# A change to a kernel

A Trainium2 kernel in raw Bass. Each change is traced through the code before it is run; then its result is given, and at the end why.

## The inputs

From the reference program:

~~~python
D_MODEL = 1024
BATCH = 1
SEQ = 512
DEPTH = 1
CHUNK = 64
POOL_WIDTH = 1024
POOL_WINDOWS = (2, 4, 8, 16)
POOL_GROUPS = len(POOL_WINDOWS)
POOL_GROUP_WIDTH = POOL_WIDTH // POOL_GROUPS
HGRN_WIDTH = 1024
HGRN_EXPAND = 128
HGRN_HEADS = HGRN_WIDTH // HGRN_EXPAND
HGRN_HEAD_V = HGRN_WIDTH // HGRN_HEADS
MIX_WIDTH = POOL_WIDTH + HGRN_WIDTH
IN_WIDTH = 2 * POOL_WIDTH + 4 * HGRN_WIDTH
EPS = 1e-6
GRID_W = 64
CTX_LEN = 256
D_MIX = D_MODEL
C_CONV = D_MIX // 2
CONV_K = 31
N_HEADS = 8
QK_NOPE = 64
QK_ROPE = 32
V_DIM = 64
Q_LORA = 384
KV_LORA = 256
D_FF = 2816
FFN_K = 3
Q_BLOCK = 128
ROPE_THETA = 10000.0
LN_EPS = 1e-5
ALPHA = (2 * DEPTH) ** 0.25
BETA = (8 * DEPTH) ** -0.25
D_IN = 2 * C_CONV + Q_LORA + KV_LORA + QK_ROPE
SOFTMAX_SCALE = (QK_NOPE + QK_ROPE) ** -0.5
_drawn_inputs = setup_inputs
def setup_inputs(seed=0):
    out = dict(first_inputs(seed))
    for name, value in second_inputs(seed + 1).items():
        if name != "x":
            out[name + "_2"] = value
    return out
def setup_inputs(seed=0):
    import zlib
    import numpy as np
    out = dict(_drawn_inputs(seed))
    spreads = {}
    factors = {'ada_b': 4.357,
     'pool_scale': 5.366,
     'hgrn_norm_w': 4.186,
     'norm_post_w': 3.524,
     'ctx_2': 7.958,
     'b_ada_2': 3.485,
     'conv_dw_b_2': 8.0,
     'conv_ln_g_2': 7.4,
     'conv_ln_b_2': 40.026,
     'q_norm_g_2': 8.0,
     'kv_norm_g_2': 8.0,
     'b_o_2': 5.389,
     'ln1_b_2': 2.683,
     'ffn_dw_b_2': 8.0,
     'b_down_2': 5.698,
     'ln2_b_2': 2.823}
    for name, (base, spread) in spreads.items():
        noise = np.random.default_rng([zlib.crc32(name.encode()), seed]).standard_normal(out[name].shape)
        drawn = base * np.exp(spread * noise) if base else spread * noise
        out[name] = __import__('jax').numpy.asarray(drawn.astype(out[name].dtype))
    for name, factor in factors.items():
        out[name] = (out[name] * factor).astype(out[name].dtype)
    return out
~~~

## The kernel

This version passes the check below. Parts that the changes do not touch are left out, as marked.

~~~python
import numpy as np
from contextlib import ExitStack
import concourse.bass as bass
from concourse import mybir
F32 = mybir.dt.float32
F32R = mybir.dt.float32r
U8 = mybir.dt.uint8
ALU = mybir.AluOpType
ACTF = mybir.ActivationFunctionType
AX = mybir.AxisListType
MUL, ADD, SUB = ALU.mult, ALU.add, ALU.subtract
S = 512
# ... lines 13 to 106 left out
    def then_inc(self, sem, *names, by=1):
        sem.n += by
        for name in names:
            if self.ins is None:
                assert name not in sem.at, name
                sem.at[name] = sem.n
            assert sem.at[name] == sem.n, name
        if self.ins is not None:
            self.ins.then_inc(sem.handle, by)
        return self
class Eng:
    def __init__(self, e):
        self.e, self.seen = e, {}
    def wait_ge(self, sem, name=None):
        if self.e is None:
            return
        if isinstance(sem, tuple):
            if name is not None:
                having = [z for z in sem if name in z.at]
                assert having, name
                for z in having:
                    self.wait_ge(z, name)
            return
        value = sem.n if name is None else sem.at[name]
        if self.seen.get(id(sem), 0) < value:
            self.e.wait_ge(sem.handle, value)
            self.seen[id(sem)] = value
# ... lines 134 to 153 left out
    def copy(self, o, i):
        return self.act(o, i, ACTF.Copy)
# ... lines 156 to 166 left out
    def cp(self, o, i):
        return self.put(lambda e: e.tensor_copy(o, i))
# ... lines 169 to 191 left out
    def of(self, name):
        return self.bufs[self.no.get(name, 0)]
# ... lines 194 to 240 left out
class Sems:
    def __init__(self, nc, ctx):
# ... lines 243 to 252 left out
        self.p_sm = sem("p_sm")
        self.a_w, self.v_w = sem("a_w"), sem("v_w")
        self.a_ev, self.v_ev = sem("a_ev"), sem("v_ev")
        self.a_ax, self.v_ax = sem("a_ax"), sem("v_ax")
# ... lines 257 to 263 left out
def vars_of(sems):
    out = []
    for z in (sems.par, sems.idn, sems.msk, sems.cs, sems.c, sems.x, sems.ctx, sems.crow, sems.out, sems.vec, sems.row, sems.raw, sems.early, sems.p_blk, sems.p_sm,
              sems.a_w, sems.v_w, sems.a_ev, sems.v_ev, sems.a_ax, sems.v_ax, sems.a_h, sems.v_h, sems.v_ada,
# ... lines 268 to 274 left out
def build_in(nc, ctx, A, out, consts, masks):
    def sb(name, shape, dt=F32, c=ctx):
        return c.enter_context(nc.sbuf_tensor(name, shape, dt))
    S_ = Sems(nc, ctx)
    EV, AX = (S_.a_ev, S_.v_ev), (S_.a_ax, S_.v_ax, S_.v_s)
# ... lines 280 to 296 left out
    main, aux = Banks(bank[0:4]), Banks(bank[4:8])
# ... lines 298 to 333 left out
    AT = sb("AT", [128, S], F32, c1)
# ... lines 335 to 345 left out
    U = [Q0[:, :], XR[0], XR[1], XR[2], XR[3], E0[:, :], KDT[:, :], AT[:, :]]
# ... lines 347 to 350 left out
    G1R = [AT[:, :], KDT[:, :]]
# ... lines 352 to 434 left out
    def y_bank(i, h):
        return main.of(("y", i, h)) if ("y", i, h) in main.no else aux.of(("y", i, h))
    def oy_bank(i, h):
        return main.of(("oy", i, h)) if h == 0 else aux.of(("oy", i, h))
    def tr_bank(q):
        return (main.of(q), S_.a_ev) if q in main.no else (aux.of(q), S_.a_ax)
# ... lines 441 to 471 left out
    def sp_prog(e):
# ... lines 473 to 489 left out
        for n in range(len(LAY)):
            fetch(n)
            if n == to_x2:
                sp.wait_ge(S_.v_ax, ("dg", 7))
# ... lines 494 to 506 left out
    def pool_prog(e):
# ... lines 508 to 510 left out
        def clear(h):
            g.wait_ge(*((S_.p_sm, ("kv", h - 1)) if h else (S_.v_h, ("h", 3))))
            g.memset(AT[:, :], 0.0).then_inc(S_.g_s, ("at0", h))
# ... lines 514 to 525 left out
        def hgrn(h, step):
# ... lines 527 to 535 left out
            elif step == 15:
                sc = sct(h % 2)
                g.wait_ge(S_.v_s, ("st", h))
                power(sc[:, 4:8], sc[:, 0:4], 4, ("pow", h))
# ... lines 540 to 546 left out
        for step in range(-8, 0):
# ... lines 548 to 552 left out
        def pool_adds(p, m):
            u, src = UP[0], UP[0]
            was = ("d", p, 0) if m else ("d", p + 1, 1) if p < 3 else None
            g.wait_ge(S_.a_ev, ("u", p, m))
# ... lines 557 to 559 left out
                d, dst = 1 << i, UP[1 + i % 2]
                if i:
                    g.wait_ge(S_.g_s)
                op = g.tt(dst[:, 16:], src[:, 16:], src[:, 16 - d:528 - d], ADD)
                op.then_inc(S_.g_s, ("us", p, m) if i == p else ("us", p, m, i))
                src = dst
        def recur(*blocks):
            for nb in blocks:
                for t in range(4):
                    for h, step in heads_at(nb, t):
                        hgrn(h, step)
        recur(32, 33, 34)
        for p in (3, 2, 1, 0):
            for m in range(2):
                if p == 3 and m == 1:
                    recur(35, 36)
                if p == 2 and m == 0:
                    recur(37)
                pool_adds(p, m)
        g.wait_ge(S_.v_s, "cv4")
        power(CST[:, 4:6], CST[:, 2:4], 2, "cpow")
        for c in range(2):
            cs = slice(2 * c, 2 * c + 2)
            g.wait_ge(S_.v_s, ("vy", c))
            power(RY[:, cs], VY[:, cs], 2, ("ry", c))
            g.wait_ge(S_.v_s, ("ex", c))
            power(RR[:, cs], EX[:, cs], 2, ("rr", c))
        g.wait_ge(S_.v_s, ("x1", 3))
        g.memset(VP[:, :, 0:15], 0.0)
        g.memset(VP[:, :, S + 15:S + 30], 0.0).then_inc(S_.g_s, "vp")
        g.wait_ge(S_.v_ax, "rk")
        power(RS[:, 8:14], RS[:, 0:6], 6, "prk")
        g.wait_ge(S_.v_ax, "rq")
        power(sct(0)[:, 4:8], sct(0)[:, 0:4], 4, "prq")
        g.wait_ge(S_.v_h, ("cq", 2))
        g.wait_ge(S_.v_h, ("kr", 2))
        g.memset(VGs[:, :, :, 1, :], 1.0).then_inc(S_.g_s, "vone")
        g.wait_ge(S_.p_sm, ("s", 7, 0))
        for j in (1, 2):
            g.wait_ge(S_.v_cv, ("cv", j))
            g.tt(DG[:, :], DG[:, :] if j > 1 else CV[:, 0, :], CV[:, j, :], ADD).then_inc(S_.g_cv, ("n1", j))
            g.wait_ge(S_.a_cv, ("sq", j))
            g.tt(VP[:, 0, 0:512], VP[:, 0, 0:512], VP[:, j, 0:512], ADD).then_inc(S_.g_cv, ("n2", j))
            g.wait_ge(S_.g_cv)
        g.wait_ge(S_.v_s, "nv")
        power(CNT[:, 8:12], CNT[:, 4:8], 4, "npw")
        for stage, groups in (("o", ((0, 2), (2, 4))), ("f", ((0, 1), (1, 2), (2, 3), (3, 4)))):
            for lo_, hi in groups:
                g.wait_ge(S_.v_s, (stage, "v", lo_))
                power(LR[:, lo_:hi], LV[:, lo_:hi], hi - lo_, (stage, "pow", lo_))
    def act_prog(e):
        a = Eng(e)
        def split(nb):
            if nb >= len(BLOCKS):
                return
            n, at, size = BLOCKS[nb]
            a.wait_ge(raw_sem(n), n)
            if nb >= NW:
                a.wait_ge(S_.p_blk, nb - NW)
            a.copy(WH[nb % NW][:, 0:size], raw_of(n)[:, at:at + size]).then_inc(S_.a_w, nb)
        def after(nb):
            split(nb + NW)
            a.wait_ge(S_.p_blk, nb)
        def hgrn(h, step):
            Vb, Kb, Bb, Qb, Gb = head_bufs(h)
            if step == -6:
                a.wait_ge(S_.p_sm, ("vt", h))
                a.copy(Vb, aux.of(("vt", h))).then_inc(S_.a_ax, ("vt", h))
            if -3 <= step < 4:
                l = step + 4
                half, blk = 1 << (l - 1), 1 << l
                Kv, Qv, Xv = halves_of(l, Kb, QM[h % 2], EW[l - 1])
                if h:
                    a.wait_ge(S_.p_sm, ("sc", h - 1, PIECE[l]))
                a.wait_ge(*((S_.v_s, ("uk", h, l)) if l > 1 else (S_.a_s, ("k", h))))
                a.copy(Xv[:, :, 0:half], Kv[:, :, 0:half]).then_inc(S_.a_s, ("xk", h, l))
                a.wait_ge(S_.v_s, ("uq", h, l))
                a.copy(Xv[:, :, half:blk], Qv[:, :, half:blk]).then_inc(S_.a_s, ("xq", h, l))
            elif step == 6:
                a.wait_ge(S_.p_sm, ("kt", h))
# ... lines 640 to 650 stand in the diff
                    op = a.act(XR[3][:, js(j)], aux.of(("o", h))[:, js(j)], ACTF.Square, acc=sct(h % 2)[:, 8 + j:9 + j])
                op.then_inc(S_.a_s, ("osq", h))
            elif step == 16:
                a.wait_ge(S_.g_s, ("pow", h))
                a.wait_ge(S_.v_h, ("h", 7))
                for j in range(4):
                    op = a.act(XT[:, h, js(j)], aux.of(("o", h))[:, js(j)], ACTF.Identity, scale=sct(h % 2)[:, 4 + j:5 + j])
                op.then_inc(S_.a_ax, ("o", h))
        def recur(nb):
            for t in range(4):
                for h, step in heads_at(nb, t):
                    hgrn(h, step)
        def gates(h):
            Vb, Kb, Bb, Qb, Gb = head_bufs(h)
            a.act(Kb, main.of(("z", h, 1)), ACTF.Sigmoid).then_inc(S_.a_ev, ("z", h, 1))
            a.wait_ge(S_.v_s, "lb")
            a.wait_ge(S_.a_ev, ("z", h, 1))
            a.act(Bb, Kb, ACTF.Identity, bias=LB[:, h:h + 1], scale=OML[:, h:h + 1])
            a.act(Kb, Kb, ACTF.Identity, bias=OML[:, h:h + 1], scale=LT[:, h:h + 1]).then_inc(S_.a_s, ("k", h))
        def head(h, b):
            Vb, Kb, Bb, Qb, Gb = head_bufs(h)
            z = main.of(("z", h, b))
            a.wait_ge(S_.p_blk, 4 * h + b)
            if h > 1:
                a.wait_ge(S_.p_sm, ("qs", h - 2))
            if b == 0:
                a.copy(Vb, z).then_inc(S_.a_ev, ("z", h, b))
            elif b == 1:
                gates(h)
            elif b == 2:
                a.copy(Qb, z).then_inc(S_.a_ev, ("z", h, b))
            else:
                if h > 1:
                    a.wait_ge(S_.v_ax, ("dg", h - 2))
                a.act(Gb, z, ACTF.Silu).then_inc(S_.a_ev, ("z", h, b))
                if h == 0:
                    a.wait_ge(S_.crow, "cr")
                    a.act(ROW["cc"], ROW["cc"], ACTF.Silu)
                    a.act(ROW["c2"], ROW["c2"], ACTF.Silu).then_inc(S_.a_s, "c2")
        a.dma(CR2[0:1, :], A["rows"][0:1, 0:D]).then_inc(S_.c, "c", by=16)
        a.dma(PC[:, :], A["params"][:, :]).then_inc(S_.par, "par", by=16)
        a.dma(IDN[:, :], consts[:, 0:128]).then_inc(S_.idn, "idn", by=16)
        a.wait_ge(S_.par, "par")
        a.wait_ge(S_.v_s, "lt")
        a.act(LT, LT, ACTF.Exp).then_inc(S_.a_s, "lt")
        for c in range(2):
            a.wait_ge(S_.p_sm, ("c", c))
            op = a.act(ROW["c"][:, 512 * c:512 * c + 512], main.of(("z", 0, 2 + c)), ACTF.Silu)
        op.then_inc(S_.a_s, "c")
        for i in (0, 2):
            a.wait_ge(S_.x[i // 2], "x")
            a.act(NORM2[i // 2], XLT[:, i, :], ACTF.Square, scale=2.0 ** -5, acc=sct(0)[:, i:i + 1]).then_inc(S_.a_s, ("xsq", i))
        for i in range(4):
            a.wait_ge(S_.g_s, "xd")
            a.wait_ge(S_.v_s, ("xsq", 3))
            a.act(XLT[:, i, :], XLT[:, i, :], ACTF.Identity, scale=sct(0)[:, 4 + i:5 + i]).then_inc(S_.a_s, ("xs", i))
        def modulated(k):
            a.wait_ge(S_.p_sm, ("xh", k))
            a.wait_ge(S_.v_s, ("a1", k // 2))
            a.act(U[k], aux.of(("xh", k)), ACTF.Identity, bias=M1[:, k:k + 1], scale=A1[:, k:k + 1]).then_inc(S_.a_ax, ("xh", k))
        def h_high(k):
            a.wait_ge(S_.a_ax, ("xh", k))
            a.copy(HH[:, k, :], U[k]).then_inc(S_.a_h, ("h", k))
        modulated(0)
        modulated(1)
        split(0)
        split(1)
        h_high(0)
        h_high(1)
        split(2)
        modulated(2)
        modulated(3)
        split(3)
        h_high(2)
        h_high(3)
        modulated(4)
        h_high(4)
        modulated(5)
        h_high(5)
        a.dma(MK[:, :], masks[:, :]).then_inc(S_.msk, by=16)
# ... lines 731 to 747 left out
        for step in range(-8, 0):
# ... lines 749 to 757 left out
        def mix(kk, src, name, gate=None):
# ... lines 759 to 761 left out
            a.copy(mix_at(kk)[0], src).then_inc(S_.a_h, ("mix", kk))
        def tail(p, m):
# ... lines 764 to 767 left out
            a.copy(DH[:, m, :], src[:, 16:]).then_inc(S_.a_h, ("d", p, m))
        def pool_gate(p, m, nb):
# ... lines 770 to 774 left out
            a.act(GPS[p % 2][:, m, :], main.of(("gp", p, m)), ACTF.Silu).then_inc(S_.a_ev, ("gp", p, m))
        def pool_u(p, m, nb):
# ... lines 777 to 782 left out
            a.copy(UP[0][:, 16:], main.of(("u", p, m))).then_inc(S_.a_ev, ("u", p, m))
        def pool_mix(p, m, nb):
            kk = 2 * p + m
            mix(kk, GPS[p % 2][:, m, :], (S_.v_ev if p else S_.v_ax, ("pm", p, m)), None if kk >= 2 else (S_.p_blk, 53))
            split(nb + NW)
        for h in range(2):
            mix(8 + h, XT[:, h, :], (S_.v_ax, ("dg", h)))
# ... lines 790 to 810 left out
        for h in range(2, 8):
            mix(8 + h, XT[:, h, :], (S_.v_ax, ("dg", h)), (S_.p_blk, 53))
        def y_squares(i, h):
# ... lines 814 to 816 left out
            a.act(XR[3], y_bank(i, h), ACTF.Square, scale=2.0 ** -5, acc=FY2[:, 4 * h + i:4 * h + i + 1])\
                .then_inc(S_.a_ev if ("y", i, h) in main.no else S_.a_ax, ("y", i, h))
            a.act(Q0[:, :], XLT[:, i, hs], ACTF.Square, scale=2.0 ** -5, acc=FE[:, 4 * h + i:4 * h + i + 1])\
                .then_inc(S_.a_st, ("gy2", i, h))
        def h_tile(stage, k, c, bias, scale):
# ... lines 822 to 832 left out
            a.copy(MH[:, k, cs], tscr(k, c)).then_inc(S_.a_h, (stage, k, c))
# ... lines 834 to 838 left out
        def vectors_out(name, n, rows, dst, done):
            a.wait_ge(S_.p_sm, name)
            a.copy(rows[0:8, 0:128 * n], aux.of(name)[0:8, 0:128 * n]).then_inc(S_.a_ax, name)
# ... lines 842 to 883 left out
        def ctx_tile(k):
            name = "hct", k // 2
            a.wait_ge(S_.p_sm, name)
            a.wait_ge(S_.v_s, "sc")
# ... lines 888 to 891 left out
            a.act(tscr(k, 0), (main if k < 6 else aux).of(name)[:, 256 * (k % 2):256 * (k % 2) + 256], ACTF.Identity,
                  bias=MC[:, k:k + 1], scale=SC1C[:, k:k + 1])\
                .then_inc(S_.a_ev if k < 6 else S_.a_ax, ("hctile", k), *[name] * (k % 2))
        def ctx_high(k):
            a.wait_ge(S_.a_ev if k < 6 else S_.a_ax, ("hctile", k))
            a.wait_ge(S_.p_blk, B_OUT + 13)
            a.copy(HCH[:, k, :], tscr(k, 0)).then_inc(S_.a_h, ("hc", k))
# ... lines 899 to 923 left out
        for k in range(8):
            h_tile("h2", k, 1, M2, SC1)
            if k == 3:
                a.wait_ge(S_.p_sm, "kvc")
                a.wait_ge(S_.v_s, ("x1", 3))
                a.copy(CKV[:, :, 0:NCTX], main.of("kvc")[:, :].rearrange("p (m n) -> p m n", m=2)).then_inc(S_.a_ev, "kvc")
        def glu(j, nb):
            a.wait_ge(S_.p_blk, nb + 1)
            a.wait_ge(S_.g_s, "vp")
            a.act(VP[:, j, 15:15 + S], main.of(("u2", j, 1)), ACTF.Sigmoid).then_inc(S_.a_ev, ("u2", j, 1))
# ... lines 934 to 936 left out
        a.copy(CKV[:, 0, NCTX:NKEY], main.of(("kv", 0))).then_inc(S_.a_ev, ("kv", 0))
        a.wait_ge(S_.a_ev)
# ... lines 939 to 944 left out
        a.copy(CKV[:, 1, NCTX:NKEY], main.of(("kv", 1))).then_inc(S_.a_ev, ("kv", 1))
        a.wait_ge(S_.a_ev)
        a.act(PTA[:, NKEY:2 * NKEY], CKV[:, 1, :], ACTF.Square).then_inc(S_.a_s, ("kvq", 1))
        split(80)
        def latent(m):
            split(77 + m + NW)
            a.wait_ge(S_.p_blk, 77 + m)
            a.copy(CQ[:, m, :], main.of(("cq", m))).then_inc(S_.a_ev, ("cq", m))
            a.wait_ge(S_.a_ev)
# ... lines 954 to 959 left out
        for i, (lo, hi) in enumerate(((0, 512), (512, NKEY))):
            for m in range(2):
                a.wait_ge(S_.v_s, ("ckn", i))
                a.copy(CKH[:, m, lo:hi], CKV[:, m, lo:hi]).then_inc(S_.a_h, ("ck", i, m))
        latent(2)
        a.wait_ge(S_.v_s, ("kr", 1))
        a.copy(KR[96:128, :], KR[64:96, :]).then_inc(S_.a_s, "krr")
        a.wait_ge(S_.a_s)
        for i in range(3):
            a.wait_ge(S_.p_blk, 76)
            a.copy(KH[i][64:128, :], KR[64:128, :]).then_inc(S_.a_h, ("kr", i))
# ... lines 971 to 973 left out
        for m in range(3):
            a.wait_ge(S_.v_s, ("cqn", 0))
            a.copy(CH[:, m, :], CQ[:, m, :]).then_inc(S_.a_h, ("cq", m))
# ... lines 977 to 982 left out
        def key_high(h):
            for part, (lo, hi) in enumerate(((NCTX, NKEY), (0, NCTX))):
# ... lines 985 to 987 left out
                z = main.of(("k", h // 2, part))
                op = a.copy(KH[h % 3][0:64, lo:hi], z[64 * (h % 2):64 * (h % 2) + 64, 0:hi - lo])
            op.then_inc(S_.a_h, ("k", h))
        def query_high(h):
            a.wait_ge(S_.v_ev, ("q", h))
            if h > 2:
                a.wait_ge(S_.p_sm, ("s", h - 3, 5))
            a.copy(QH[h % 3], TMPQ[:, :]).then_inc(S_.a_h, ("q", h))
        def value_tiles(g, q):
# ... lines 997 to 1002 left out
            z = main.of(("v", g, q))
            for i in range(2):
                op = a.copy(VGs[:, 2 * q + i, 2 * g:2 * g + 2, 0:3:2, :],
                            z[:, 256 * i:256 * i + 256].rearrange("p (a s n) -> p a s n", a=2, s=2))
            op.then_inc(S_.a_ev, ("v", g, q))
        def maxima(h, j):
            c = 4 * (h % 2) + j
            a.wait_ge(S_.v_ax, ("mx", h, j))
# ... lines 1011 to 1013 left out
        def power_of(h, t):
# ... lines 1015 to 1018 left out
            a.act(PR[s % 3], main.of(("s", h, t)), ACTF.Exp, scale=SCALE).then_inc(S_.a_ev, ("s", h, t))
        def values_out(h):
# ... lines 1021 to 1026 left out
            a.copy(OTS[i][me[0]:me[1], :], z[me[0]:me[1], :])
            a.copy(SU[i][me[0]:me[1], :], z[other[0]:other[1], :]).then_inc(S_.a_ax, ("ov", h))
# ... lines 1029 to 1037 left out
        def pair_high(p):
            a.wait_ge(S_.v_s, ("pair", p))
            a.copy(MH[:, 4 + p, :], OTS[p % 2]).then_inc(S_.a_h, ("m", 4 + p))
# ... lines 1041 to 1101 left out
        for j in range(4):
# ... lines 1103 to 1106 left out
            a.copy(MH[:, j, :], CV[:, j, :]).then_inc(S_.a_h, ("m", j))
# ... lines 1108 to 1132 left out
        for j in range(22):
            ys = [YG[(2 * j + m) % 4] for m in range(2)]
            for m in range(2):
# ... lines 1136 to 1143 left out
                a.act(ys[m], main.of(("up", j, m)), ACTF.Identity, bias=col("ffn_dw_b_2", 22 * m + j),
                      scale=tap(1, 22 * m + j)).then_inc(S_.a_s, ("up", j, m))
            a.wait_ge(S_.v_ev, ("up", j, 0))
            a.act(ys[0], ys[0], ACTF.Silu).then_inc(S_.a_s, ("gs", j))
            a.wait_ge(S_.v_s, ("gv", j))
            a.copy(AH[:, j, :], ys[0]).then_inc(S_.a_h, ("f", j))
# ... lines 1150 to 1165 left out
    def dve_prog(e):
# ... lines 1167 to 1199 left out
        v.wait_ge(S_.par, "par")
        hlb = col("hgrn_lower_bounds", 0, 8)
        v.tt(LT, hlb, hlb, SUB).then_inc(S_.v_s, "lt")
        for i in (1, 3):
            v.wait_ge(S_.x[i // 2], "x")
            if i > 1:
                v.wait_ge(S_.v_s, ("xsq", 1))
            v.dot(NORM2[2], XLT[:, i, :], XLT[:, i, :], MUL, sct(0)[:, i:i + 1], scale=1.0 / D).then_inc(S_.v_s, ("xsq", i))
        v.wait_ge(S_.a_s, ("xsq", 2))
        v.wait_ge(S_.v_s, ("xsq", 3))
        v.ts(sct(0)[:, 8:12], sct(0)[:, 0:4], EPS1, None, ADD).then_inc(S_.v_s, "xv")
        def first_dots(p, shift):
            for n in FIRST_ADA:
                if LAY[n][2] == 2 * p + 8 * (1 - shift):
                    for i, vec in dots_of(n):
                        dot(n, i, vec)
        def scales(p):
            ks = slice(2 * p, 2 * p + 2)
            v.wait_ge(S_.v_ada, ("ada_w", 2 * p + 9, "c"))
            v.wait_ge(S_.v_ada, ("ada_w", 2 * p + 1, "c"))
            v.stt(A1[:, ks], M1[:, 8 + 2 * p:10 + 2 * p], 1.0, col("norm_pre_w", 2 * p, 2), ADD, MUL)\
                .then_inc(S_.v_s, ("a1", p))
        def h_low_first(*ks):
            for k in ks:
                lo(HL[:, k, :], U[k], HH[:, k, :], ("h", k), ("h", k))
        first_dots(0, 0)
        first_dots(0, 1)
        scales(0)
        first_dots(1, 0)
        split(0)
        split(1)
        first_dots(1, 1)
        scales(1)
        split(2)
        first_dots(2, 0)
        first_dots(2, 1)
        scales(2)
        split(3)
        h_low_first(4)
        first_dots(3, 0)
        h_low_first(5)
        first_dots(3, 1)
        scales(3)
        h_low_first(6, 7, 0, 1, 2, 3)
        def hgrn(h, step):
            Vb, Kb, Bb, Qb, Gb = head_bufs(h)
            Qm = QM[h % 2]
            def up(l):
                half, blk = 1 << (l - 2), 1 << (l - 1)
                Kv, Qv = halves_of(l - 1, Kb, Qm)
                f = pairs_of(h, l - 1)
                n = 512 // blk
                if l == 2:
                    v.wait_ge(S_.p_sm, ("sc", h, 0))
                else:
                    v.wait_ge(S_.g_s, ("tot", h, l - 1))
                    v.wait_ge(S_.v_s, ("uq", h, l - 1))
                v.wait_ge(S_.a_s, ("xk", h, l - 1))
                v.tt(Kv[:, :, 0:half], Kv[:, :, 0:half], f[:, :, 1:2].broadcast_to([128, n, half]), MUL).then_inc(S_.v_s, ("uk", h, l))
                v.wait_ge(S_.a_s, ("xq", h, l - 1))
                v.tt(Qv[:, :, half:blk], Qv[:, :, half:blk], f[:, :, 0:1].broadcast_to([128, n, half]), MUL)\
                    .then_inc(S_.v_s, ("uq", h, l))
            def sc(l):
                half, blk = (0, 128) if l == 0 else (1 << (l - 1), 1 << l)
                o = AT[:, :].rearrange("p (j n b) -> p j n b", n=128 // blk, b=blk)[:, :, :, half:blk]
                at = 256 * (1 - l % 2)
                bk = aux.of(("sc", h, PIECE[l]))
                d = (bk if l == 0 else bk[:, at:at + 256]).rearrange("p (j n b) -> p j n b", j=4, b=blk - half)
                m = MKv[:, l, :].rearrange("p (j n b) -> p j n b", j=1, b=blk)[:, :, :, half:blk]\
                    .broadcast_to([128, 4, 128 // blk, blk - half])
                v.wait_ge(S_.p_sm, ("sc", h, PIECE[l]))
                if l == 0:
                    v.wait_ge(S_.g_s, ("at0", h))
                    v.wait_ge(S_.msk, "m")
                else:
                    v.wait_ge(S_.v_ax, ("in", h, l - 1))
                v.where(o, m, d).then_inc(S_.v_ax, ("in", h, l), *[("sc", h, PIECE[l])] * (l % 2 == 0))
            if step == -3:
                v.wait_ge(S_.a_s, ("k", h))
                v.wait_ge(S_.a_ev, ("z", h, 2))
# ... lines 1280 to 1292 stand in the diff
                    v.wait_ge(S_.p_sm, ("qs", h - 1))
                for c in range(3):
                    kv = aux.of(("kv", h))[:, js(c)]
                    if c == 0:
                        op = v.cp(SS[:, 0, :], kv)
                    else:
                        v.wait_ge(S_.v_s)
                        op = v.stt(SS[:, c, :], SS[:, c - 1, :], totals(h, 8)[:, c:c + 1], kv, MUL, ADD)
                    op.then_inc(S_.v_s, *[("ss", h), ("kv", h)] * (c == 2))
            elif step == 15:
                v.wait_ge(S_.a_s, ("osq", h))
                v.ts(sct(h % 2)[:, 0:4], sct(h % 2)[:, 8:12], 1.0 / 128, EPS1, MUL, ADD).then_inc(S_.v_s, ("st", h))
            elif step == 19:
                v.wait_ge(S_.p_sm, ("dg", h))
                v.wait_ge(S_.a_ev, ("z", h, 3))
                v.stt(XT[:, h, :], aux.of(("dg", h)), col("hgrn_norm_w"), Gb, MUL, MUL)\
                    .then_inc(S_.v_ax, ("dg", h))
        v.wait_ge(S_.a_s, "lt")
        v.recip(OML, LT).then_inc(S_.v_s)
        v.wait_ge(S_.v_s)
        v.tt(LT, LT, OML, MUL).then_inc(S_.v_s)
        v.wait_ge(S_.v_s)
        v.tt(LB, LT, LT, SUB).then_inc(S_.v_s)
        v.wait_ge(S_.v_s)
        v.ts(LT, LB, 1.0, None, SUB)
        v.ts(OML, LB, -1.0, 1.0, MUL, ADD).then_inc(S_.v_s, "lb")
        first = LATER_ADA[0]
        dot(first, 0, "c")
        split(NW)
        dot(first, 1, "c")
        v.wait_ge(S_.msk, "m")
        for n in (1, 2, 3):
            split(NW + n)
        for step in range(-8, 0):
            hgrn(0, step)
        for h in range(1, 8):
            for b in range(4):
                nb = 4 * h + b
                for t in range(4):
                    for h2, step in heads_at(nb, t):
                        hgrn(h2, step)
                    dots(nb, t)
                after(nb)
        def mix_low(kk, src):
            lo(mix_at(kk)[1], src, mix_at(kk)[0], ("mix", kk), ("mix", kk))
        def tail(p, m):
            src, wd = UP[1 + p % 2], 2 << p
            v.wait_ge(S_.g_s, ("us", p, m))
            v.tt(src[:, 16:16 + wd], src[:, 16:16 + wd], FAC[:, 16 * p:16 * p + wd], MUL).then_inc(S_.v_s)
            v.wait_ge(S_.v_s)
            v.stt(src[:, 16:], src[:, 16:], 1.0 / wd, UP[0][:, 16:], MUL, SUB).then_inc(S_.v_s, ("pd", p, m))
            lo(DL[:, m, :], src[:, 16:], DH[:, m, :], ("d", p, m), ("d", p, m))
        def pool_mix(p, m, nb):
            v.wait_ge(S_.p_blk, nb)
            kk = 2 * p + m
            x = GPS[p % 2][:, m, :]
            v.wait_ge(S_.a_ev, ("gp", p, m))
            bks, sem = (main, S_.v_ev) if p else (aux, S_.v_ax)
            v.stt(x, bks.of(("pm", p, m)), col("pool_scale", kk), x, MUL, MUL).then_inc(sem, ("pm", p, m))
            mix_low(kk, x)
            split(nb + NW)
        def with_dots(nb):
            for t in range(4):
                for h, step in heads_at(nb, t) if nb < B_OUT else ():
                    hgrn(h, step)
                dots(nb, t)
        v.wait_ge(S_.v_ada, ("ada_w", 23, "c"))
        v.tt(G1, M1[:, 16:24], col("norm_post_w", 0, 8), MUL).then_inc(S_.v_s, "g1")
        for h in range(2):
            mix_low(8 + h, XT[:, h, :])
        for nb in range(32, 36):
            with_dots(nb)
            if nb == 35:
                tail(3, 0)
            split(nb + NW)
        for p, nb in ((2, 36), (1, 42), (0, 48)):
            with_dots(nb)
            split(nb + NW)
            tail(p + 1, 1)
            with_dots(nb + 1)
# ... lines 1373 to 1400 left out
        for nb in range(B_OUT, B_OUT + 14):
# ... lines 1402 to 1418 left out
            elif nb == B_OUT + 8:
# ... lines 1420 to 1426 left out
                v.ts(SC1C, MC[:, 8:16], 1.0, None, ADD).then_inc(S_.v_s, "sc")
# ... lines 1428 to 1503 left out
        def conv(place):
            for j, k in CONV[place]:
                if k == 0:
                    if j == 3:
                        v.wait_ge(S_.vec, "g2")
                    v.wait_ge(S_.v_ev, ("u2", j, 0))
# ... lines 1510 to 1514 left out
        def glu(j, nb):
            v.wait_ge(S_.a_ev, ("u2", j, 1))
            v.wait_ge(S_.p_blk, nb)
            v.tt(VP[:, j, 15:15 + S], VP[:, j, 15:15 + S], main.of(("u2", j, 0)), MUL).then_inc(S_.v_ev, ("u2", j, 0))
        def roped(part):
            lo_, hi = ((NCTX, NKEY), (0, NCTX))[part]
            n, z = hi - lo_, main.of(("kr", part))
# ... lines 1522 to 1524 left out
            v.tt(KR[64:96, lo_:hi], z[64:96, 0:n], CS[64:96, lo_:hi], MUL).then_inc(S_.v_ev, ("kr", part))
            v.wait_ge(S_.v_ev, ("kr", part))
# ... lines 1527 to 1541 left out
        v.ts(RS[:, 0:6], aux.of("rk")[:, 0:6], 1.0 / 256, EPS2, MUL, ADD).then_inc(S_.v_ax, "rk")
# ... lines 1543 to 1566 left out
        for i in range(3):
            v.wait_ge(S_.a_h, ("kr", i))
            v.tt(KL[i][64:128, :], KR[64:128, :], KH[i][64:128, :].bitcast(F32), SUB).then_inc(S_.v_h, ("kr", i))
            if i == 0:
                v.wait_ge(S_.p_sm, "rq")
                v.ts(sct(0)[:, 0:4], aux.of("rq")[:, 0:4], 1.0 / 384, EPS2, MUL, ADD).then_inc(S_.v_ax, "rq")
# ... lines 1573 to 1596 left out
        def query(h):
# ... lines 1598 to 1600 left out
            v.tt(TMPQ[:, :], main.of(("q", h)), CS[:, NCTX:NKEY], MUL).then_inc(S_.v_ev, ("q", h))
        def query_low(h):
            lo(QL[h % 3], TMPQ[:, :], QH[h % 3], ("q", h), ("q", h))
        def key_low(h):
            v.wait_ge(S_.a_h, ("k", h))
            for part, (lo_, hi) in enumerate(((NCTX, NKEY), (0, NCTX))):
                z = main.of(("k", h // 2, part))[64 * (h % 2):64 * (h % 2) + 64, 0:hi - lo_]
                v.tt(KL[h % 3][0:64, lo_:hi], z, KH[h % 3][0:64, lo_:hi].bitcast(F32), SUB)\
                    .then_inc(S_.v_ev, *[("k", h // 2, part)] * (h % 2), *[("kl", h)] * part)
        def maxima(h, j):
# ... lines 1611 to 1614 left out
            v.maxneg(NM[:, c:c + 1], PB[2 + (j % 2 if h == 0 else 0)][:, 0:NKEY]).then_inc(S_.v_ax, ("mx", h, j), ("mx2", h, j))
# ... lines 1616 to 1665 left out
        v.ts(cv_, st[:, 4:8], 1.0 / 512, EPS2, MUL, ADD).then_inc(S_.v_ax, "cvs")
        v.wait_ge(S_.v_ax, "cvs")
# ... lines 1668 to 1689 left out
        v.ts(CNT[:, 0:1], CNT[:, 0:1], 1.0, None, MUL).then_inc(S_.v_ax, "cvd1", "cvd2")
        def residual(stage, i, h, z, gate, x):
            hs = slice(512 * h, 512 * h + 512)
            done = S_.v_ax if h == (stage == "o") else S_.v_ev
# ... lines 1694 to 1753 left out
        for j in range(22):
            ys = [YG[(2 * j + m) % 4] for m in range(2)]
            for m in range(2):
# ... lines 1757 to 1759 left out
                y, z = ys[m], main.of(("up", j, m))
                v.wait_ge(S_.a_s, ("up", j, m))
                v.stt(y[:, 1:S], z[:, 0:S - 1], tap(0, 22 * m + j), y[:, 1:S], MUL, ADD).then_inc(S_.v_s, ("dw", j, m))
                v.wait_ge(S_.v_s, ("dw", j, m))
                v.stt(y[:, 0:S - 1], z[:, 1:S], tap(2, 22 * m + j), y[:, 0:S - 1], MUL, ADD)\
                    .then_inc(S_.v_ev, ("up", j, m))
            v.wait_ge(S_.a_s, ("gs", j))
            v.wait_ge(S_.v_ev, ("up", j, 1))
            v.tt(ys[0], ys[0], ys[1], MUL).then_inc(S_.v_s, ("gv", j))
            lo(AL[:, j, :], ys[0], AH[:, j, :], ("f", j), ("f", j))
        def f_residual(i, h):
            tile_done("fy", i, h, B_DOWN + 10, B_DOWN + 21)
            residual("f", i, h, (main if h else aux).of(("fy", i, h)), row_of["g2"], YG[0])
        def last_half(c):
            gate, cs, x = row_of["g2"], slice(512 + 256 * c, 768 + 256 * c), YG[c][:, 0:256]
            z = (aux.of("fy3") if c else main.of(("fy", 3, 1)))[:, 0:256]
            v.wait_ge(S_.p_sm, ("fy3", c))
            v.wait_ge(S_.v_st)
            v.tt(x, z, gate[:, cs], MUL).then_inc(S_.v_ev)
            v.wait_ge(S_.v_ev)
# ... lines 1780 to 1833 left out
    def pe_prog(e):
        pe = Eng(e)
        def take(name, at=None):
            bk = main.take(name, at)
            if main.before(name) is not None:
                pe.wait_ge(EV, main.before(name))
# ... lines 1840 to 1891 left out
        def plain_tile(b, k):
            n = FIRST_W[b // 2]
            pe.wait_ge(raw_sem(n), n)
            pe.wait_ge(S_.a_ax, ("xh", k))
            return pe.mm(zs[b], raw_of(n)[:, 1024 * (b % 2) + 128 * k:1024 * (b % 2) + 128 * k + 128], U[k], k == 0, False)
        def first_tile(b, k):
            wh, wl = WH[b], WL[b]
            pe.wait_ge(S_.v_w, b)
            pe.wait_ge(S_.v_h, ("h", k))
            op = pe.mm3(zs[b], wh[:, js(k)], wl[:, js(k)], hh(k), hl(k), False, k == 7)
            if k == 7:
                op.then_inc(S_.p_blk, b)
        pe.wait_ge(S_.c, "c")
        pe.wait_ge(S_.g_s, "ones")
        for c in range(2):
            pe.mm(zs[2 + c], ONES[0:1, :], CR2[0:1, 512 * c:512 * c + 512], True, True).then_inc(S_.p_sm, ("c", c))
        awake(WARM[0])
        x_tiles(0, 1, 2, 3)
        awake(WARM[1])
        for b in range(2):
            for k in (0, 1):
                plain_tile(b, k)
        x_tiles(4, 5)
        for b in (2, 3):
            for k in (0, 1):
                plain_tile(b, k)
        for n in range(2):
            for b in (2 * n, 2 * n + 1):
                for k in (2, 3):
                    op = plain_tile(b, k)
            op.then_inc(S_.p_sm, ("plain", FIRST_W[n]))
            if n == 0:
                x_tiles(6, 7)
        for p, bs in ((2, (0, 1)), (2, (2, 3)), (3, (1, 0)), (3, (2, 3))):
            for k in (2 * p, 2 * p + 1):
                for b in bs:
                    first_tile(b, k)
        def hgrn(h, step):
            Vb, Kb, Bb, Qb, Gb = head_bufs(h)
            def sc(bk, l, at, n):
                half, blk = (0, 64) if l == 0 else (1 << (l - 1), 1 << l)
                k, q = (Kb, Qb) if l == 0 else (EW[l - 1], EW[l - 1])
                for c in range(8):
                    cs, rs = slice(64 * c, 64 * c + 64), slice(64 * (c % 2), 64 * (c % 2) + 64)
                    op = pe.mm(bk[rs, at + n * c:at + n * c + n], k[:, cs],
                               q[:, cs].rearrange("p (n b) -> p n b", b=blk)[:, :, half:blk], True, True)
                return op
            def turned_v(h):
                bk = take_aux(("vt", h), 3)
                pe.wait_ge(S_.a_ev, ("z", h, 0))
                for j in range(4):
                    op = pe.tr(bk[:, js(j)], head_bufs(h)[0][:, js(j)], IDN[:, :])
                op.then_inc(S_.p_sm, ("vt", h))
            if step == -7 and h == 0:
                turned_v(0)
            elif step == -3:
                bk = take_aux(("sc", h, 0), 3)
                pe.wait_ge(S_.a_s, ("k", h))
                pe.wait_ge(S_.a_ev, ("z", h, 2))
                sc(bk, 0, 0, 64).then_inc(S_.p_sm, ("sc", h, 0))
            elif step == 5:
                for l in (1, 3, 5):
                    bk = take_aux(("sc", h, PIECE[l]), PIECE[l])
                    pe.wait_ge(S_.a_s, ("xq", h, l + 1))
                    sc(bk, l, 0, 32)
                    sc(bk, l + 1, 256, 32).then_inc(S_.p_sm, ("sc", h, PIECE[l]))
                bk = take(("s7", h), 3)
                pe.wait_ge(S_.a_s, ("xq", h, 7))
                for j in range(4):
                    op = pe.mm(bk[64 * (j % 2):64 * (j % 2) + 64, 64 * (j // 2):64 * (j // 2) + 64], EW[6][:, 128 * j:128 * j + 64],
                               EW[6][:, 128 * j + 64:128 * j + 128], True, True)
                op.then_inc(S_.p_sm, ("sc", h, 4))
                bk = take_aux(("kt", h), 0)
                pe.wait_ge(S_.v_s, ("uk", h, 8))
                for j in range(4):
                    op = pe.tr(bk[:, js(j)], Kb[:, js(j)], IDN[:, :])
                op.then_inc(S_.p_sm, ("kt", h))
            elif step == 9:
                if h < 7:
                    turned_v(h + 1)
# ... lines 1972 to 1978 stand in the diff
                pe.wait_ge(S_.a_ax, ("kt", h))
                for j in range(3):
                    op = pe.mm(kv[:, js(j)], KDT[:, js(j)], Vb[:, js(j)], True, True)
                op.then_inc(S_.p_sm, ("kv", h))
            elif step == 13:
                bk = aux.of(("o", h))
                pe.wait_ge(S_.v_s, ("ss", h))
                for j in range(1, 4):
                    op = pe.mm(bk[:, js(j)], QM[h % 2][:, js(j)], SS[:, j - 1, :], False, j == 3, True)
                op.then_inc(S_.p_sm, ("qs", h))
            elif step == 18:
                bk = take_aux(("dg", h), 0)
                pe.wait_ge(S_.a_ax, ("o", h))
                for j in range(4):
                    op = pe.tr(bk[:, js(j)], XT[:, h, js(j)], IDN[:, :])
                op.then_inc(S_.p_sm, ("dg", h))
        for h in range(1, 8):
            for b in range(4):
                nb = 4 * h + b
                def tick(t):
                    if nb == 4 and t == 0:
                        for step in range(-8, 0):
                            hgrn(0, step)
                    for h2, step in heads_at(nb, t):
                        hgrn(h2, step)
                tiles(take(("z", h, b), (nb - 4) % 3), nb, hh, hl, TK, 8, tick)
        def pool_mix(p, m, nb):
            tiles(take(("pm", p, m)) if p else take_aux(("pm", p, m)), nb, lambda k: DH[:, k, :], lambda k: DL[:, k, :], (), 2,
                  ready=lambda k: ("d", p, k))
        def pool_tiles(name, nb):
            def tick(t):
                for h, step in heads_at(nb, t):
                    hgrn(h, step)
            tiles(take(name, (nb - 4) % 3 if nb < 38 else None), nb, hh, hl, TK, 8, tick)
        for m in range(2):
            pool_tiles(("gp", 3, m), 32 + m)
        for m in range(2):
            pool_tiles(("u", 3, m), 34 + m)
        for p, nb in ((2, 36), (1, 42), (0, 48)):
            for m in range(2):
                pool_tiles(("gp", p, m), nb + m)
            pool_tiles(("u", p, 0), nb + 2)
            for m in range(2):
                pool_mix(p + 1, m, nb + 3 + m)
            pool_tiles(("u", p, 1), nb + 5)
        def rows(bks, nb, xs, first, last, which=range(4), done=True):
            wh, wl = WH[nb % NW], WL[nb % NW]
            pe.wait_ge(S_.v_w, nb)
            for q, (xh, xl, ready) in enumerate(xs):
                cs = slice(512 * q, 512 * q + 512)
                pe.wait_ge(*ready)
                for i in which:
                    op = pe.mm3(bks[i], xh[:, js(i)], xl[:, js(i)], wh[:, cs], wl[:, cs], first and q == 0, last and q == 1)
            if done:
                op.then_inc(S_.p_blk, nb)
            return op
        def by_token(bks, blocks, name, alone=False, turn=None, early=()):
            for i in range(4):
                for n, (nb, xs) in enumerate(blocks):
                    if turn and i == 3 and n == 3:
                        turn()
                    if n == 0 and i in early:
                        continue
                    op = rows(bks, nb, xs, alone and n == 0, n == 3, (i,), i == (2 if early and n == 0 else 3))
                if i < 3:
                    op.then_inc(S_.p_sm, (name, i))
        def mixes(k):
            return [(*mix_at(kk % 16), (S_.v_h, ("mix", kk % 16))) for kk in (k, k + 1)]
        def turned(name, *cols):
            for n, z in enumerate(cols):
                op = pe.tr(aux.of(name)[0:8, js(n)], z, IDN[:, :])
            op.then_inc(S_.p_sm, name)
        ys = [take(("y", i, 0)) for i in range(3)] + [take_aux(("y", 3, 0))]
        at = aux.no[("y", 3, 0)]
        for n, k in enumerate((4, 6, 8, 2, 10, 12, 14, 0)):
            if n == 4:
                for m in range(2):
                    pool_mix(0, m, B_OUT + 4 + m)
            rows(ys, B_OUT + n + 2 * (n >= 4), mixes(k), n == 0, n == 7)
            if n == 0:
# ... lines 2059 to 2169 left out
        def scores(h, t):
            bk = take(("s", h, t), t % 2)
            pe.wait_ge(S_.v_h, ("q", h))
            pe.wait_ge(S_.v_ev, ("kl", h))
# ... lines 2174 to 2178 left out
        def values(h, t):
            bk = take_aux(("ov", h), 2 + h % 2) if t == 0 else aux.of(("ov", h))
            pe.wait_ge(S_.g_s, "vone")
            pe.wait_ge(S_.a_ev, ("v", h // 4, 2))
            pe.wait_ge(S_.a_ev, ("s", h, t))
# ... lines 2184 to 2241 left out
        halves(B_UP, [("up", 0, 0), ("up", 0, 1), ("up", 1, 0)], "h3",
               lambda: turn_tiles("h3", 1, XLT, "x2", {0: 3, 1: 1, 2: 2, 3: 0}))
        for i in range(3, 44):
            tiles(take(("up", i // 2, i % 2)), B_UP + i, hh, hl, (), 8)
# ... lines 2246 to 2281 left out
    main.again()
# ... lines 2283 to 2369 left out
~~~

## The check

Each version is built for the chip and then run in the instruction-level simulator with its race detector on. The run must end, and the outputs must be finite and agree with the reference within bounds. A version can fail by a data race, a semaphore race, a deadlock, NaN or inf, wrong values, a read of memory that it has not written, or a refusal by the build. The simulator fills memory that was never written with NaN and refuses most reads of bytes that still belong to an earlier tile.

## Change 1, to the kernel above

~~~diff
--- before.py
+++ after.py
@@ -640,11 +640,6 @@
                 if h:
                     a.wait_ge(S_.p_sm, ("kv", h - 1))
                 a.copy(KDT[:, :], aux.of(("kt", h))).then_inc(S_.a_ax, ("kt", h))
-                a.wait_ge(S_.v_ax, ("in", h, 6))
-                for odd in range(2):
-                    op = a.copy(AT[0:64, :].rearrange("p (j n) -> p j n", n=128)[:, odd:4:2, 64:128],
-                                main.of(("s7", h))[64 * odd:64 * odd + 64, 0:128].rearrange("p (j n) -> p j n", n=64))
-                op.then_inc(S_.a_ev, ("s7", h))
             elif step == 14:
                 a.wait_ge(S_.p_sm, ("qs", h))
                 for j in range(4):
@@ -1280,13 +1275,21 @@
                 if h > 1:
                     v.wait_ge(S_.p_sm, ("qs", h - 2))
                 v.tt(Qm, Qb, Bb, MUL).then_inc(S_.v_s, ("uq", h, 1))
-            if -2 <= step < 5:
+            if -2 <= step < 4:
                 up(step + 4)
+            if step == 3:
+                up(8)
             if step == -1:
                 sc(0)
             elif step == 6:
                 for l in range(1, 7):
                     sc(l)
+                v.wait_ge(S_.p_sm, ("sc", h, 4))
+                v.wait_ge(S_.v_ax, ("in", h, 6))
+                for odd in range(2):
+                    op = v.cp(AT[0:64, :].rearrange("p (j n) -> p j n", n=128)[:, odd:4:2, 64:128],
+                              main.of(("s7", h))[64 * odd:64 * odd + 64, 0:128].rearrange("p (j n) -> p j n", n=64))
+                op.then_inc(S_.v_ev, ("s7", h))
             elif step == 10:
                 v.wait_ge(S_.p_sm, ("kv", h))
                 if h:
@@ -1972,7 +1975,7 @@
                 bk = take_aux(("o", h), 0)
                 pe.wait_ge(S_.a_ax, ("vt", h))
                 pe.wait_ge(S_.v_ax, ("in", h, 6))
-                pe.wait_ge(S_.a_ev, ("s7", h))
+                pe.wait_ge(S_.v_ev, ("s7", h))
                 for j in range(4):
                     pe.mm(bk[:, js(j)], AT[:, js(j)], Vb[:, js(j)], j == 0, False, True)
                 kv = take_aux(("kv", h), 1)
~~~

### Trace

1. Hunks, in order.
 - ACT `hgrn` step 6: removes the wait on `v_ax ("in", h, 6)` and the two copies from `main.of(("s7", h))` to `AT[0:64]`, with the `a_ev ("s7", h)` increment.
 - DVE `hgrn`: `up(8)` moves from step 4 to step 3, after `up(7)`.
 - DVE step 6: after `sc(1..6)` come waits on `p_sm ("sc", h, 4)` and `v_ax ("in", h, 6)`, then the two copies, then `v_ev ("s7", h)`.
 - PE step 9: waits for `("s7", h)` on `v_ev` instead of `a_ev`.

2. Removed ACT block: which later ACT work leaned on the `("in", h, 6)` wait? The KDT copy comes before it. Step 14 waits `p_sm ("qs", h)`. PE issues `qs` after its step 9, where it waits `v_ax ("in", h, 6)`, so step 14 still comes after those masked writes. Between them, ACT runs next-head steps such as -6 (`p_sm ("vt", h+1)`, written to that head's Vb) and -3 onward, whose EW writes wait `p_sm ("sc", h-1, PIECE[l])`. The buffers reused by `head(h, b)` wait on `("qs", h-2)`. No printed ACT write touches AT or the mask bytes in that gap.

3. `up` range by hand. Before, steps -2..4 gave l=2..8. Now steps -2..3 give l=2..7, and step 3 adds l=8. Each level runs once, so `("uk", h, 8)` and `("uq", h, 8)` each get one increment, and order within the DVE queue stays 7 then 8. PE's wait on `("uk", h, 8)` at step 5 still finds its name.

4. Can `up(8)` read too early? It waits `g_s ("tot", h, 7)`, `v_s ("uq", h, 7)`, `a_s ("xk", h, 7)`, then `a_s ("xq", h, 7)` before the Q write. ACT's `xk` 7 copy itself waits `v_s ("uk", h, 7)`, so the K write of level 7 has completed, and ACT has read Kv[0:64 of 128] before it is scaled. `xq` 7 waits `("uq", h, 7)` likewise. This matters because the DVE drain does not make a same-engine read-after-write safe, as the Trainium skill's VectorE page states. All edges here are semaphores. Elements last written by `up(6)` are covered too, since the `uk` 7 count includes the earlier increments.

5. Can `up(8)` at step 3 form a cycle? It needs ACT's step-3 copies with l=7. These need DVE's `up(7)`, which stands just before, and `p_sm ("sc", h-1, 4)` if `PIECE[7]` is 4, which PE raised sixteen ticks earlier. Head 0 has step 3 at nb=4, t=3. What DVE now defers is `dots(4, 3)` and `after(4)`, whose split serves block 4+NW. ACT's step-3 copies do not need that block. Head 3: step 3 at nb=16, t=3, the same distances. Head 7: step 3 at nb=32, t=3, inside `with_dots(32)`, with `split(32+NW)` after it. If the previous head's step 19 stands behind it in that tick, it produces `("dg", h-1)`. ACT asks for that only in the b=3 gate of head h+1, or in later mixes, after step 3 of h.

6. Does Pool deliver `("tot", h, 7)` without needing DVE's later work? The deciding lines 527 to 534 are left out. Printed Pool waits near it are `clear(h)` on `("kv", h-1)` and step 15 of the previous head on `("st", h-1)`, which falls at step -1 of h. Both come earlier than step 3. No printed line gives a cycle.

7. New DVE wait `p_sm ("sc", h, 4)`: raised by PE at step 5 after four matmuls into the s7 bank. PE gets there after `take_aux` of the piece banks, whose last readers belong to earlier work, and after `("xq", h, 7)`, which ACT supplies. DVE has issued `up(8)` already. In step 6, `sc(1)` to `sc(6)` release pieces with `v_ax`. None of PE's step-5 waits depends on the s7 copies of the same head. The old ACT path reached the same data through `("kt", h)`, a later increment; the direct name is sufficient for s7's writes.

8. AT overlap on DVE. `sc(0)` covers whole 128-blocks and the later levels cover halves. The copy writes rows 0:64, columns 64:128 of j=0,2, then of j=1,3. The wait on `("in", h, 6)` orders it after all seven predicated writes. Shapes: output [64, 2, 64]; input 0:128 rearranged to [64, 2, 64]. PE put j at rows 64*(j%2), columns 64*(j//2), so odd=1 reads j=1 and 3. Values are unchanged. The two copies touch different j blocks, so no wait is needed between them, and the increment on the second is an in-order DVE completion.

9. Operand legality. fp32 in one PSUM bank is read by VectorE as a single tensor input, and SBUF is written. For odd=1 the input starts at partition 64 and the output at 0. `key_low` already has DVE take a PSUM input from 64 into `KL[...][0:64]`, and the two-SBUF-inputs quadrant hazard needs two SBUF inputs, while here there is one input, in PSUM. `v.cp` is already used at step 10.

10. Release of main bank 3. The next `take(("s7", h+1), 3)` waits `EV, main.before(name)`, and `EV` is `(a_ev, v_ev)`. The tuple branch selects the semaphore with the name in `at`, so `("s7", h)` resolves to `v_ev`. For h=0 the predecessor resolves by the same rule. The z tiles of heads 1 to 7 and the gp and u tiles below block 38 use `(nb-4) % 3`, slots 0..2, so bank 3 is not shared with those running tiles. PE therefore cannot write it while DVE reads it.

11. PE step 9 waits `v_ev ("s7", h)` before reading AT. `("kv", h)` comes after those matmuls, and `clear(h+1)` on Pool waits for it, so the memset follows both DVE's write and PE's read. `v_ev` is raised in DVE queue order, and both name and count come from the same emission, so no mixed-increment wait appears. Whether a left-out line still asks for `a_ev ("s7", ...)` is not visible; no printed one does.

12. Weighing: no fault in the printed lines. The riskiest access is the DVE write into AT before PE's matmuls, closed by `pe.wait_ge(S_.v_ev, ("s7", h))`, with bank reuse closed by the `EV` tuple. The remaining doubt is the unseen Pool totals behind the earlier `up(8)`. The forecast is a pass.

Verdict before the run: it passes the check (chance of passing: 88 in 100).

### Result

The version passed the check. It also gave the right result on a Trainium2 chip.

## Why change 1 passed

A near version failed with a data race:

~~~text
RaceCondition: Single-core race (core 0)
WRITE(AT) without proper synchronization with prior op WRITE(AT) which is DVE instruction #94, but this WRITE is only synchronized with DVE instructions through #93.
Prior Instruction I-8377 : DVE CopyPredicated wait:S[v_ax]>=6 out=[dt.float32@AT_set+32:[[512, 128], [64, 8], [1, 32]]] in=[dt.uint8@MK_set+800:[[896, 128], [0, 4], [64, 2], [1, 32]], dt.float32@PB3_set+768:[[1024, 128], [1, 256]]]  update:S[v_ax]++1
Current Instruction I-8379 : DVE TensorCopy wait:S[p_sm]>=18 out=[dt.float32@AT_set+64:[[512, 64], [256, 2], [1, 64]]] in=[dt.float32@PB1_set+512:[[1024, 64], [1, 128]]] 
~~~

From that version to this one:

~~~diff
--- before.py
+++ after.py
@@ -1286,4 +1286,5 @@
                     sc(l)
                 v.wait_ge(S_.p_sm, ("sc", h, 4))
+                v.wait_ge(S_.v_ax, ("in", h, 6))
                 for odd in range(2):
                     op = v.cp(AT[0:64, :].rearrange("p (j n) -> p j n", n=128)[:, odd:4:2, 64:128],
~~~

The easiest break is on AT. `sc(6)` writes columns 32:64 of every 64-column block in AT. The moved `v.cp` then writes rows 0:64, columns 64:128 of each 128-column block, so the two output patterns overlap in columns 96:128. Both writers now sit on the Vector engine. The change keeps them ordered with `v.wait_ge(S_.v_ax, ("in", h, 6))`, the wait that ACT had before the copies moved.

The near version lacks only that line. Its message pairs the CopyPredicated at `AT_set+32` with the TensorCopy at `AT_set+64`. The copy carries only `S[p_sm]>=18`, the wait for the s7 matmuls, and is synchronized with DVE instructions only through #93, while the masked write is #94. The deciding rule, from the message, is that queue order alone does not order two Vector writes of the same bytes. The Trainium skill's VectorE page says as much for a same-engine read-after-write, but measures no write-after-write.

Further on, `pe.wait_ge(S_.v_ev, ("s7", h))` orders the copies before PE reads AT. `EV` contains `v_ev`, so the next `take(("s7", h), 3)` can wait for the new reader. `up(8)` keeps its own semaphore waits at step 3. The near version on a chip: not run.

The trace in hindsight. The forecast was right. Step 8 decided it: the wait on `("in", h, 6)` orders the copy after all seven predicated writes, `sc(0)` to `sc(6)`, which is the order the near version lost. Step 12 ranks PE's read as the riskiest access instead; the near run shows the Vector write pair as a real risk.

Step 5 is false in "which PE raised sixteen ticks earlier": with its own pairing of step 3 with the previous head's step 19, PE's step 5 lies fourteen ticks back. The conclusion stands.

Step 5's block numbers rest on the unprinted `heads_at`, and step 6 rests on the left-out Pool lines. The result settles the doubts about a cycle through `up(8)` and about a leftover `a_ev` wait for s7.

To carry over. When a copy moves onto the engine that already writes part of its destination, check that it still waits on the semaphore of the last overlapping write, since the checker does not accept Vector queue order for two writes of the same bytes.
